# A change to a kernel

A Trainium2 kernel in Tile. Each change is traced through the code before it is run; then its result is given, and at the end why.

## The inputs

From the reference program:

~~~python
D_MODEL = 1024
BATCH = 1
SEQ = 512
DEPTH = 2
MEM_LEN = 256
EPS = 1e-6
NEG_INF = -1e30
FORCE_SCORE = 1e4
CONV_CH = 512
CONV_WIDTH = 31
NSA_HEADS = 8
NSA_KV_GROUPS = 2
NSA_HEAD_DIM = 64
CMP_BLOCK = 32
CMP_STRIDE = 16
CMP_HIDDEN = 256
SLC_BLOCK = 64
N_SELECT = 16
WINDOW = 512
NSA_QBLOCK = 64
MLA_HEADS = 4
Q_RANK = 384
KV_RANK = 256
QK_NOPE = 128
QK_ROPE = 64
V_DIM = 128
ROPE_THETA = 10000.0
ATTN_QBLOCK = 128
REL_BUCKETS = 32
REL_MAX_DIST = 128
XATTN_HEADS = 4
XATTN_HEAD_DIM = 128
FFN_HIDDEN = -(-8 * D_MODEL // (3 * 256)) * 256
IN_SIZES = (2 * CONV_CH, NSA_HEADS * NSA_HEAD_DIM, 6 * NSA_KV_GROUPS * NSA_HEAD_DIM, 3 * NSA_HEADS, Q_RANK, KV_RANK, QK_ROPE, 3 * D_MODEL)
IN_COLS = 2 * CONV_CH + NSA_HEADS * NSA_HEAD_DIM + 6 * NSA_KV_GROUPS * NSA_HEAD_DIM + 3 * NSA_HEADS + Q_RANK + KV_RANK + QK_ROPE + 3 * D_MODEL
kernel_name = 'hybrid_conformer_nsa_mla_block'
~~~

The reference program's inputs, by name, type and shape:

~~~text
x: float32 [1, 512, 1024]
mem: float32 [1, 256, 1024]
positions: int32 [1, 512]
rel_bias: float32 [32, 8]
norm_mix: float32 [2, 1024]
norm_xattn: float32 [2, 1024]
norm_mem: float32 [2, 1024]
norm_ffn: float32 [2, 1024]
norm_final: float32 [1024]
w_in: float32 [2, 1024, 6104]
conv_w: float32 [2, 31, 512]
conv_b: float32 [2, 512]
conv_ln_g: float32 [2, 512]
conv_ln_b: float32 [2, 512]
w_branch_conv: float32 [2, 512, 1024]
cmp_pos_k: float32 [2, 32, 64]
cmp_w1_k: float32 [2, 2048, 256]
cmp_b1_k: float32 [2, 256]
cmp_w2_k: float32 [2, 256, 64]
cmp_pos_v: float32 [2, 32, 64]
cmp_w1_v: float32 [2, 2048, 256]
cmp_b1_v: float32 [2, 256]
cmp_w2_v: float32 [2, 256, 64]
w_branch_nsa: float32 [2, 512, 1024]
mla_norm_q: float32 [2, 384]
mla_norm_kv: float32 [2, 256]
w_uq: float32 [2, 384, 768]
w_ukv: float32 [2, 256, 1024]
w_branch_mla: float32 [2, 512, 1024]
w_out: float32 [2, 1024, 1024]
w_xq: float32 [2, 1024, 512]
w_xkv: float32 [2, 1024, 1024]
w_xo: float32 [2, 512, 1024]
w_gate_up: float32 [2, 1024, 5632]
w_down: float32 [2, 2816, 1024]
~~~

## The kernel

This version passes the check below. Parts that the changes do not touch are left out, as marked.

~~~python
import math
from contextlib import ExitStack
import concourse.bass as bass
import concourse.tile as tile
from concourse import mybir
from concourse._compat import with_exitstack
F32 = mybir.dt.float32
F32R = mybir.dt.float32r
I32 = mybir.dt.int32
AF = mybir.ActivationFunctionType
OP = mybir.AluOpType
PSUM = bass.MemoryType.PSUM
DRAM = bass.MemoryType.DRAM
L = 2
T = 512
D = 1024
NT = T // 128
KD = D // 128
MEM = 256
EPS = 1e-6
NEG = -1e30
CH = 512
TAPS = 31
HEADS = 8
NCMP = 31
FFN = 2816
NBIAS = 640
Z_A, Z_B, Z_Q = 0, 512, 1024
Z_KC, Z_VC, Z_KS, Z_VS, Z_KW, Z_VW = 1536, 1664, 1792, 1920, 2048, 2176
Z_G, Z_CQ, Z_CKV, Z_KR = 2304, 2328, 2712, 2968
Z_M = 3032
def pieces(value, bits, n):
    out = []
    for _ in range(n - 1):
        e = math.frexp(value)[1]
        step = 2.0 ** (e - bits)
        part = math.floor(value / step) * step
        out.append(part)
        value -= part
    return out + [value]
@with_exitstack
def kernel_body(ctx, tc, x, mem, positions, rel_bias, norm_mix, norm_xattn, norm_mem, norm_ffn, norm_final,
# ... lines 43 to 45 left out
                      w_xq, w_xkv, w_xo, w_gate_up, w_down,
                      c_ident, c_flip, c_onehot, c_freq, out, dbg=None):
    nc = tc.nc
    cst = ctx.enter_context(tc.tile_pool(name="cst", bufs=1))
    sb = ctx.enter_context(tc.tile_pool(name="sb", bufs=1))
    ps = ctx.enter_context(tc.tile_pool(name="ps", bufs=1, space=PSUM))
    dr = ctx.enter_context(tc.tile_pool(name="dr", bufs=1, space=DRAM))
    BUFS = {"op": 32, "P": 6, "PTh": 2, "PTl": 2, "raw": 2, "wh": 3, "wl": 3, "o8": 2, "u": 2, "ca": 4, "BT": 1,
            "st": 16, "gB": 1, "vec": 1, "b1": 1, "h1": 2, "kc": 1, "vc": 1, "g24": 1}
    PBUFS = {"mm": 3, "pv": 1, "s": 2, "t": 2}
    def new(tag, shape=(128, 512), dt=F32, name=None):
        return sb.tile(list(shape), dt, name=name or tag, tag=tag, bufs=BUFS[tag])
    def bank(tag, name=None):
        return ps.tile([128, 512], F32, name=name or f"ps_{tag}", tag=tag, bufs=PBUFS[tag])
    def f(ap):
        return ap.bitcast(F32)
    def mm3(o, lh, ll, rh, rl, start, stop):
        nc.tensor.matmul(o, lh, rh, start=start, stop=False)
        nc.tensor.matmul(o, lh, rl, start=False, stop=False)
        nc.tensor.matmul(o, ll, rh, start=False, stop=stop)
    def hilo(hi, lo, src, scale=None):
        if scale is None:
            nc.scalar.copy(hi, src)
            nc.vector.tensor_tensor(lo, src, f(hi), op=OP.subtract)
        else:
            nc.scalar.activation(hi, src, AF.Copy, scale=scale)
            nc.vector.scalar_tensor_tensor(lo, src, scale, f(hi), op0=OP.mult, op1=OP.subtract)
    def load(parts):
        raw = new("raw", (128, 2048))
        for view, src in parts(raw):
            nc.sync.dma_start(view, src)
        return raw
    def unit(src, shape):
        n = math.prod(shape)
        h = new("wh", (128, 1024), F32R)
        l = new("wl", (128, 1024), F32R)
        names = " ".join("abc"[:len(shape)])
        kw = dict(zip("abc", shape))
        hv = h[:, :n].rearrange(f"p ({names}) -> p {names}", **kw) if len(shape) > 1 else h[:, :n]
        lv = l[:, :n].rearrange(f"p ({names}) -> p {names}", **kw) if len(shape) > 1 else l[:, :n]
        hilo(hv, lv, src)
        return hv, lv
    def fm_blocks(w, cols, kt):
        per = 2048 // (kt * 128)
        for i in range(0, len(cols), per):
            c = cols[i:i + per]
            n = len(c)
            def parts(raw):
                rv = raw[:, :kt * n * 128].rearrange("p (k c) -> p k c", k=kt)
                j = 0
                while j < n:
                    e = j + 1
                    while e < n and c[e] == c[e - 1] + 128:
                        e += 1
                    yield (rv[:, :, j * 128:e * 128],
                           w[:, c[j]:c[j] + (e - j) * 128].rearrange("(k p) c -> p k c", p=128))
                    j = e
            raw = load(parts)
            rv = raw[:, :kt * n * 128].rearrange("p (k c) -> p k c", k=kt)
            for j in range(n):
                yield unit(rv[:, :, j * 128:(j + 1) * 128], (kt, 128))
    def fm_gemm(o, wu, xs, kt, cols=((0, 512),)):
        wh, wl = wu
        for c0, c1 in cols:
            for k in range(kt):
                xh, xl = xs(k)
                mm3(o[:, c0:c1], wh[:, k, :], wl[:, k, :], xh[:, c0:c1], xl[:, c0:c1], k == 0, k == kt - 1)
    ident = cst.tile([128, 128], F32, name="ident")
    nc.scalar.dma_start(ident, c_ident)
    mhalf = cst.tile([128, 4], F32, name="mhalf")
    nc.vector.memset(mhalf, -0.5)
    zero1 = cst.tile([128, 1], F32, name="zero1")
    nc.vector.memset(zero1, 0.0)
    xd = dr.tile([T, D], F32, name="xd")
    bd = dr.tile([2, 128, 4, 512], F32, name="bd")
    vd = dr.tile([HEADS, NBIAS], F32, name="vd")
    hTh = cst.tile([128, KD, T], F32R, name="hTh")
    hTl = cst.tile([128, KD, T], F32R, name="hTl")
    def hx(k):
        return hTh[:, k, :], hTl[:, k, :]
    def rows_bcast(src, n):
        return bass.AP(tensor=src.tensor, offset=src.offset, ap=[[0, 128], [1, n]])
    def load_gain(vec):
        g = new("gB", (128, D))
        nc.scalar.dma_start(g, rows_bcast(vec, D))
        return g
    def rstd_of(ss, n):
        r = new("st", (128, 8), name="rs")
        if n == 2:
            nc.vector.scalar_tensor_tensor(r[:, 0:1], ss[:, 0:1], EPS, ss[:, 1:2], op0=OP.add, op1=OP.add)
        else:
            nc.vector.tensor_scalar(r[:, 0:1], ss[:, 0:1], EPS, None, op0=OP.add)
        nc.gpsimd.tensor_tensor(r[:, 1:2], r[:, 0:1], mhalf[:, 0:1], op=OP.pow)
        return r[:, 1:2]
    def norm_rows(halves, g):
        ss = new("st", (128, 8), name="ss")
# ... lines 142 to 149 left out
        return hn
    def turn(src, n):
        tp = bank("t")
        for c in range(n):
            nc.tensor.transpose(tp[:, c * 128:(c + 1) * 128], src[:, c * 128:(c + 1) * 128], ident)
        return tp
    def norm_to_hT(halves, g, t):
        for i, h in enumerate(norm_rows(halves, g)):
            tp = turn(h, 4).rearrange("p (k c) -> p k c", k=4)
            hilo(hTh[:, 4 * i:4 * i + 4, t * 128:(t + 1) * 128], hTl[:, 4 * i:4 * i + 4, t * 128:(t + 1) * 128], tp)
    def show(name, ap, view=None):
        if dbg is not None and name in dbg:
            dst = dbg[name] if view is None else view(dbg[name])
            nc.gpsimd.dma_start(dst, ap)
    cosT = cst.tile([128, NT, 32], F32, name="cosT")
    sinT = cst.tile([128, NT, 32], F32, name="sinT")
    nsinT = cst.tile([128, NT, 32], F32, name="nsinT")
    def rotary_tables():
        pi = cst.tile([128, NT], I32, name="pos_i")
        nc.scalar.dma_start(pi, positions.rearrange("o (t p) -> p (o t)", p=128))
        fq = cst.tile([128, 32], F32, name="freq")
        nc.scalar.dma_start(fq, c_freq)
        pf = cst.tile([128, NT], F32, name="pos_f")
        nc.vector.tensor_copy(pf, pi)
        a = new("P", name="ang")[:, 0:128].rearrange("p (t d) -> p t d", t=NT)
        k = new("P", name="turns")[:, 0:128].rearrange("p (t d) -> p t d", t=NT)
        for t in range(NT):
            nc.vector.tensor_scalar(a[:, t, :], fq, pf[:, t:t + 1], None, op0=OP.mult)
        magic = 1.5 * 2.0 ** 23
        for e in (17, 6, 0):
            period = 2.0 * math.pi * 2.0 ** e
            nc.vector.tensor_scalar(k, a, 1.0 / period, magic, op0=OP.mult, op1=OP.add)
            nc.vector.tensor_scalar(k, k, magic, None, op0=OP.subtract)
            for c in pieces(period, 11, 4):
                nc.vector.scalar_tensor_tensor(a, k, -c, a, op0=OP.mult, op1=OP.add)
        lim = 3.1415925
        nc.vector.tensor_scalar(a, a, lim, -lim, op0=OP.min, op1=OP.max)
        nc.scalar.activation(sinT, a, AF.Sin)
        nc.vector.tensor_scalar(nsinT, sinT, -1.0, None, op0=OP.mult)
        nc.vector.tensor_scalar(a, a, math.pi / 2, None, op0=OP.add)
        nc.vector.tensor_scalar(k, a, math.pi, -2.0 * math.pi, op0=OP.is_gt, op1=OP.mult)
        nc.vector.tensor_tensor(a, a, k, op=OP.add)
        nc.vector.tensor_scalar(a, a, lim, -lim, op0=OP.min, op1=OP.max)
        nc.scalar.activation(cosT, a, AF.Sin)
    def bias_tables():
        rb = new("st", (128, 8), name="rb")[0:33]
        nc.vector.memset(rb, NEG)
        nc.scalar.dma_start(rb[0:32], rel_bias)
        oh = new("gB", (128, D), name="oh")[0:33, 0:NBIAS]
        nc.scalar.dma_start(oh, c_onehot)
        flip = new("vec", (128, 256), name="flip")[:, 0:128]
        nc.scalar.dma_start(flip, c_flip)
        for c0, c1 in ((0, 512), (512, NBIAS)):
            v = bank("mm")
            nc.tensor.matmul(v[0:HEADS, 0:c1 - c0], rb, oh[:, c0:c1], start=True, stop=True)
            s = new("P", name="vs")
            nc.vector.tensor_copy(s[0:HEADS, 0:c1 - c0], v[0:HEADS, 0:c1 - c0])
            nc.scalar.dma_start(vd[:, c0:c1], s[0:HEADS, 0:c1 - c0])
        for h in range(HEADS):
            r = new("P", name="br")
            nc.sync.dma_start(r, bass.AP(tensor=vd.tensor, offset=vd.offset + h * NBIAS, ap=[[1, 128], [1, 512]]))
            b = bank("mm")
            nc.tensor.matmul(b, flip, r, start=True, stop=True)
            s = new("P", name="bs")
            nc.vector.tensor_copy(s, b)
            nc.scalar.dma_start(bd[h // 4, :, h % 4, :], s)
    seen = cst.tile([128, 1], F32, name="seen")
    nc.gpsimd.memset(seen, 1.0)
    nc.gpsimd.affine_select(out=seen, in_=seen, pattern=[[0, 1]], compare_op=OP.is_ge, fill=0.0, base=-31,
                            channel_multiplier=1)
    def tm_accs(tags):
        return [bank(tag) for tag in tags]
    def tm_gemm(accs, units, ks, kt, tail):
        units = list(units) if tail is None else units
        held = []
        i = 0
        def run(group, t):
            for k, wh, wl in group:
                xh, xl = ks(k)
                xh, xl = xh[:, t * 128:(t + 1) * 128], xl[:, t * 128:(t + 1) * 128]
                o = accs[t][:, 0:wh.shape[-1]]
                nc.tensor.matmul(o, xh, wh, start=k == 0, stop=False)
                nc.tensor.matmul(o, xh, wl, start=False, stop=False)
                nc.tensor.matmul(o, xl, wh, start=False, stop=k == kt - 1)
        total = None
        for group in units:
            held.append(group)
            if len(held) > tail:
                g = held.pop(0)
                for t in range(NT):
                    run(g, t)
        for t in range(NT):
            for g in held:
                run(g, t)
            yield t
    def stack_q(dst, src, odd, scale):
        a, b = (slice(64, 128), slice(0, 64)) if odd else (slice(0, 64), slice(64, 128))
        nc.scalar.activation(dst[a], src[a], AF.Copy, scale=scale)
        nc.vector.scalar_tensor_tensor(dst[b], src[a], scale, f(dst[a]), op0=OP.mult, op1=OP.subtract)
    def stack_k(da, db, src, second):
        r = slice(64, 128) if second else slice(0, 64)
        o = slice(0, 64) if second else slice(64, 128)
        nc.scalar.copy(da[r], src[r])
        nc.scalar.copy(da[o], src[r])
        nc.vector.tensor_tensor(db[r], src[r], f(da[r]), op=OP.subtract)
        nc.vector.tensor_tensor(db[o], src[r], f(da[r]), op=OP.subtract)
    def mix(l, x_src, g_mix, x_now):
        W = w_in[l]
        v1 = new("vec", (128, 256), name="v1")
        for m in range(4):
            nc.scalar.dma_start(v1[m * TAPS:(m + 1) * TAPS, 0:128], conv_w[l, :, m * 128:(m + 1) * 128])
        for i, vec in enumerate((conv_b, conv_ln_g, conv_ln_b)):
            nc.scalar.dma_start(v1[i * 4:i * 4 + 4, 128:256], vec[l].rearrange("(m p) -> m p", p=128))
        for i, vec in enumerate((cmp_pos_k, cmp_pos_v)):
            nc.scalar.dma_start(v1[12 + 16 * i:28 + 16 * i, 128:256], vec[l].rearrange("(k q) d -> k (q d)", q=2))
        gL = new("gB", (128, D), name="gL")
        nc.scalar.dma_start(gL[:, 0:384], rows_bcast(mla_norm_q[l], 384))
        nc.scalar.dma_start(gL[:, 384:640], rows_bcast(mla_norm_kv[l], 256))
        for t in range(NT):
            norm_to_hT(x_now(t), g_mix, t)
        show(f"hT{l}", f(hTh))
        if l == 0:
            rotary_tables()
        tv = bank("t")
        nc.tensor.transpose(tv[:, 0:124], v1[0:124, 0:128], ident[0:124, 0:124])
        nc.tensor.transpose(tv[:, 124:168], v1[0:44, 128:256], ident[0:44, 0:44])
        vT = cst.tile([128, 168], F32, name=f"vT{l}")
        nc.vector.tensor_scalar(vT[:, 0:124], tv[:, 0:124], 0.5, None, op0=OP.mult)
        nc.vector.tensor_copy(vT[:, 124:168], tv[:, 124:168])
        cw = vT[:, 0:124].rearrange("p (m j) -> p m j", m=4)
        cb, lg, lb = vT[:, 124:128], vT[:, 128:132], vT[:, 132:136]
        pos2 = [vT[:, 136:152], vT[:, 152:168]]
        g24 = new("g24", (128, NT, 24))
        cqT = [(new("op", dt=F32R), new("op", dt=F32R)) for _ in range(3)]
        krot = new("P", name="krot")
        def x_units(n, cols):
            w = sum(c1 - c0 for c0, c1 in cols)
            for k0 in range(0, KD, 4):
                def parts(raw):
                    rv = raw[:, :4 * w].rearrange("p (k c) -> p k c", k=4)
                    j = 0
                    for c0, c1 in cols:
                        yield (rv[:, :, j:j + c1 - c0],
                               W[k0 * 128:(k0 + 4) * 128, c0:c1].rearrange("(k p) c -> p k c", p=128))
                        j += c1 - c0
                rv = load(parts)[:, :4 * w].rearrange("p (k c) -> p k c", k=4)
                for k in range(0, 4, 2):
                    h, lo = unit(rv[:, k:k + 2, :], (2, w))
                    yield [(k0 + k + i, h[:, i, :], lo[:, i, :]) for i in range(2)]
        def latent(src, n, g, dst, t):
            ss = new("st", (128, 8), name="ss")
            cn = new("P", name="cn")
            nc.scalar.activation(cn[:, 0:n], src, AF.Square, scale=n ** -0.5, accum_out=ss[:, 0:1])
            r = rstd_of(ss, 1)
            nc.vector.scalar_tensor_tensor(cn[:, 0:n], src, r, g, op0=OP.mult, op1=OP.mult)
            tp = turn(cn, n // 128)
            for k in range(n // 128):
                s = slice(t * 128, (t + 1) * 128)
                hilo(dst[k][0][:, s], dst[k][1][:, s], tp[:, k * 128:(k + 1) * 128])
        def rope(dst, src, n, t):
            s4 = src.rearrange("p h (q d) -> p h q d", q=2)
            d4 = dst.rearrange("p h (q d) -> p h q d", q=2)
            tmp = new("P", name="rt")
            nc.vector.tensor_tensor(tmp[:, 0:n * 64].rearrange("p (h d) -> p h d", d=32),
                                    src.rearrange("p h (q d) -> p (h q) d", q=2),
                                    cosT[:, t, None, :].to_broadcast([128, 2 * n, 32]), op=OP.mult)
            nc.vector.tensor_tensor(d4[:, :, 0, :], s4[:, :, 1, :],
                                    nsinT[:, t, None, :].to_broadcast([128, n, 32]), op=OP.mult)
            nc.vector.tensor_tensor(d4[:, :, 1, :], s4[:, :, 0, :],
                                    sinT[:, t, None, :].to_broadcast([128, n, 32]), op=OP.mult)
            nc.vector.tensor_tensor(dst, dst, tmp[:, 0:n * 64].rearrange("p (h d) -> p h d", h=n), op=OP.add)
        accs = tm_accs(("mm", "mm", "mm", "pv"))
        for t in tm_gemm(accs, x_units(472, ((Z_G, Z_CKV), (Z_KR, Z_M))), hx, KD, 2):
            a = accs[t]
            nc.scalar.activation(g24[:, t, :], a[:, 0:24], AF.Tanh, scale=0.5)
            nc.vector.tensor_scalar(g24[:, t, :], g24[:, t, :], 1.0, 0.5, op0=OP.add, op1=OP.mult)
            rope(krot[:, t * 64:(t + 1) * 64].rearrange("p (h d) -> p h d", h=1),
                 a[:, 408:472].rearrange("p (h d) -> p h d", h=1), 1, t)
            latent(a[:, 24:408], 384, gL[:, 0:384], cqT, t)
        kpe = (new("op", dt=F32R), new("op", dt=F32R))
        tp = bank("t")
        for t in range(NT):
            nc.tensor.transpose(tp[0:64, t * 128:(t + 1) * 128], krot[:, t * 64:(t + 1) * 64], ident)
        stack_k(kpe[0], kpe[1], tp, False)
        ckvT = [(new("op", dt=F32R), new("op", dt=F32R)) for _ in range(2)]
        V = [[new("op", dt=F32R) for g in range(2)] for b in range(2)]
        Vv = [[V[b][g].rearrange("p (j c) -> p j c", j=4) for g in range(2)] for b in range(2)]
        accs = tm_accs(("mm", "mm", "mm", "pv"))
        for t in tm_gemm(accs, x_units(512, ((Z_VS, Z_KW), (Z_VW, Z_G), (Z_CKV, Z_KR))), hx, KD, 2):
            a = accs[t]
            for b in range(2):
                for g in range(2):
                    o = b * 128 + g * 64
                    hilo(Vv[b][g][:, t, 0:64], Vv[b][g][:, t, 64:128], a[:, o:o + 64])
            latent(a[:, 256:512], 256, gL[:, 384:640], ckvT, t)
        X = []
        K2 = [[None, None], [None, None]]
        Q2 = [None] * HEADS
        cols = [Z_KC, Z_VC, Z_KS, Z_KW] + [Z_Q + 128 * i for i in range(4)]
        for i, wu in enumerate(fm_blocks(W, cols, KD)):
            p = bank("mm")
            fm_gemm(p, wu, hx, KD)
            if i < 2:
                xt = new("o8", (128, 2, 16, 64), F32R, name="xt")
                for g in range(2):
                    xf = new("P", name="xf")
                    xv = xf[:, 0:496].rearrange("p (k c) -> p k c", k=16)
                    r = slice(g * 64, g * 64 + 64)
                    for q in range(2):
                        o = slice(q * 64, q * 64 + 64)
                        base = p[r]
                        view = bass.AP(tensor=base.tensor, offset=base.offset + q,
# ... lines 362 to 375 left out
        kc = new("kc", (128, 2, 2, 32), F32R)
        nc.vector.memset(f(kc), 0.0)
        vc = new("vc", (32, 2, 128), F32R)
        nc.vector.memset(f(vc), 0.0)
        def w2_parts(w, reps):
            def parts(raw):
                rv = raw[:, :reps * 128].rearrange("p (k r c) -> p k r c", k=2, r=reps)
                for r in range(reps):
                    yield rv[:, :, r, :], w.rearrange("(k p) c -> p k c", p=128)
            return parts
        for i, (w1, xt) in enumerate(((cmp_w1_k[l], X[0]), (cmp_w1_v[l], X[1]))):
            p = bank("mm")
            n = 2 * NCMP
            for k0 in range(0, 16, 8):
                raw = load(lambda raw: [(raw.rearrange("p (k c) -> p k c", k=8),
                                         w1[k0 * 128:(k0 + 8) * 128, :].rearrange("(k p) c -> p k c", p=128))])
                rv = raw.rearrange("p (k c) -> p k c", k=8)
                for k1 in range(0, 8, 4):
                    wh, wl = unit(rv[:, k1:k1 + 4, :], (4, 256))
                    for k2 in range(4):
                        k = k0 + k1 + k2
                        mm3(p[0:n, 0:256], xt[:, 0, k, 0:n], xt[:, 1, k, 0:n], wh[:, k2, :], wl[:, k2, :],
                            k == 0, k == 15)
            b1 = new("b1", (64, 256))
            vec = (cmp_b1_k, cmp_b1_v)[i]
            nc.scalar.dma_start(b1, bass.AP(tensor=vec.tensor, offset=vec[l].offset, ap=[[0, 64], [1, 256]]))
            h1 = new("h1", (64, 256))
            u = new("h1", (64, 256), name="gu")
            nc.vector.tensor_tensor(h1[0:n], p[0:n, 0:256], b1[0:n], op=OP.add)
            nc.vector.tensor_tensor(u[0:n], h1[0:n], h1[0:n], op=OP.mult)
            nc.vector.tensor_scalar(u[0:n], u[0:n], 0.044715, 1.0, op0=OP.mult, op1=OP.add)
            nc.vector.tensor_tensor(u[0:n], u[0:n], h1[0:n], op=OP.mult)
            nc.scalar.activation(u[0:n], u[0:n], AF.Tanh, scale=math.sqrt(2.0 / math.pi))
            nc.vector.scalar_tensor_tensor(h1[0:n], u[0:n], 1.0, h1[0:n], op0=OP.add, op1=OP.mult)
            tp = bank("t")
            for k in range(2):
                nc.tensor.transpose(tp[:, k * 64:k * 64 + n], h1[0:n, k * 128:(k + 1) * 128], ident[0:n, 0:n])
            hT = new("h1", (128, 2, 2, 64), F32R, name="h1T")
            tv = tp[:, 0:128].rearrange("p (k c) -> p k c", k=2)[:, :, 0:n]
            hilo(hT[:, 0, :, 0:n], hT[:, 1, :, 0:n], tv, 0.5)
            if i == 0:
                raw2 = load(w2_parts(cmp_w2_k[l], 2))
                w2k = unit(raw2[:, 0:256].rearrange("p (k c) -> p k c", k=2), (2, 128))
                o = bank("mm")
                for k in range(2):
                    mm3(o[:, 0:n], w2k[0][:, k, :], w2k[1][:, k, :], hT[:, 0, k, 0:n], hT[:, 1, k, 0:n],
                        k == 0, k == 1)
                ov = o[:, 0:n].rearrange("p (g c) -> p g c", g=2)
                hilo(kc[:, 0, :, 0:NCMP], kc[:, 1, :, 0:NCMP], ov)
            else:
                raw2 = load(w2_parts(cmp_w2_v[l], 1))
                w2v = unit(raw2[:, 0:128].rearrange("p (k c) -> p k c", k=2), (2, 64))
                o = bank("mm")
                for g in range(2):
                    c = slice(g * NCMP, (g + 1) * NCMP)
                    for k in range(2):
                        mm3(o[0:NCMP, g * 64:(g + 1) * 64], hT[:, 0, k, c], hT[:, 1, k, c], w2v[0][:, k, :],
                            w2v[1][:, k, :], k == 0, k == 1)
                ov = o[0:NCMP, 0:128].rearrange("p (g c) -> p g c", g=2)
                hilo(vc[0:NCMP, :, 0:64], vc[0:NCMP, :, 64:128], ov)
        if l == 0:
            bias_tables()
        o_nsa = new("o8", (128, 4, T), name="o_nsa")
        for g in range(2):
            BT = new("BT", (128, 4, 512))
            nc.sync.dma_start(BT, bd[g])
            for i in range(NT):
                n = (i + 1) * 128
                q = slice(i * 128, (i + 1) * 128)
                pv = bank("pv")
                gates = g24[:, i, g * 12:(g + 1) * 12].rearrange("p (h b) -> p h b", b=3)
                first = True
                nb = 8 * (i + 1) - 1
                S = bank("s")
# ... lines 450 to 453 left out
                A = new("P", name="Pc")
# ... lines 455 to 478 left out
                for b in range(2):
# ... lines 480 to 482 left out
                    P = []
                    for h in range(4):
                        S = bank("s")
# ... lines 486 to 515 left out
        for m in range(4):
# ... lines 517 to 526 left out
            us.append(u)
            c = new("ca", name="ca")
            us[m] = (u, c)
            tc.cur_priority += 100000
            nc.vector.tensor_scalar(c, u[:, 0:T], cw[:, m, 0:1], cb[:, m:m + 1], op0=OP.mult, op1=OP.add)
            for j in range(1, TAPS):
                nc.vector.scalar_tensor_tensor(c, u[:, j:j + T], cw[:, m, j:j + 1], c, op0=OP.mult, op1=OP.add)
            tc.cur_priority -= 100000
        kn = [None] * 4
        Vm = [None] * NT
        raw = load(lambda raw: [(raw.rearrange("p (k c) -> p k c", k=2),
                                 w_ukv[l].rearrange("(k p) c -> p k c", p=128))])
        rv = raw.rearrange("p (k h c) -> p k h c", k=2, h=4)
        wkh = new("wh", (128, 1024), F32R), new("wl", (128, 1024), F32R)
        wvh = new("wh", (128, 1024), F32R), new("wl", (128, 1024), F32R)
        for k in range(2):
            for w, c0 in ((wkh, 0), (wvh, 128)):
                hilo(w[0][:, k * 512:(k + 1) * 512].rearrange("p (h c) -> p h c", h=4),
                     w[1][:, k * 512:(k + 1) * 512].rearrange("p (h c) -> p h c", h=4), rv[:, k, :, c0:c0 + 128])
        for h in range(4):
            p = bank("mm")
            for k in range(2):
                c = slice(k * 512 + h * 128, k * 512 + (h + 1) * 128)
                mm3(p, wkh[0][:, c], wkh[1][:, c], ckvT[k][0], ckvT[k][1], k == 0, k == 1)
            kn[h] = (new("op", dt=F32R), new("op", dt=F32R))
            hilo(kn[h][0], kn[h][1], p)
        for t in range(NT):
            p = bank("mm")
            s = slice(t * 128, (t + 1) * 128)
            for k in range(2):
                c = slice(k * 512, (k + 1) * 512)
                mm3(p, ckvT[k][0][:, s], ckvT[k][1][:, s], wvh[0][:, c], wvh[1][:, c], k == 0, k == 1)
            Vm[t] = (new("op", dt=F32R), new("op", dt=F32R))
            hilo(Vm[t][0], Vm[t][1], p)
        wq = w_uq[l].rearrange("(k p) (h c) -> p k h c", p=128, h=4)
        raw = load(lambda raw: [(raw[:, k * 256:(k + 1) * 256].rearrange("p (h c) -> p h c", h=4),
                                 wq[:, k, :, 128:192]) for k in range(3)])
        wp = unit(raw[:, 0:768].rearrange("p (k c) -> p k c", k=3), (3, 256))
        qrot = []
        for t in range(NT):
            p = bank("mm")
            s = slice(t * 128, (t + 1) * 128)
            for k in range(3):
                mm3(p[:, 0:256], cqT[k][0][:, s], cqT[k][1][:, s], wp[0][:, k, :], wp[1][:, k, :], k == 0, k == 2)
            qr = new("P", name="qr")
            rope(qr[:, 0:256].rearrange("p (h d) -> p h d", h=4), p[:, 0:256].rearrange("p (h d) -> p h d", h=4), 4, t)
            qrot.append(qr)
        qpe = [None] * 4
        for m in range(2):
            tp = bank("t")
            for t in range(NT):
                nc.tensor.transpose(tp[:, t * 128:(t + 1) * 128], qrot[t][:, m * 128:(m + 1) * 128], ident)
            for o in range(2):
                qpe[2 * m + o] = new("op", dt=F32R)
                stack_q(qpe[2 * m + o], tp, o == 1, 1.0)
        qn = [None] * 4
        for h0 in range(0, 4, 2):
# ... lines 584 to 586 left out
            for h in range(h0, h0 + 2):
                p = bank("mm")
                c = slice((h - h0) * 128, (h - h0 + 1) * 128)
                for k in range(3):
                    mm3(p, wn[0][:, k, c], wn[1][:, k, c], cqT[k][0], cqT[k][1], k == 0, k == 2)
                qn[h] = (new("op", dt=F32R), new("op", dt=F32R))
                hilo(qn[h][0], qn[h][1], p)
        sc = (128 + 64) ** -0.5
        o_mla = new("o8", (128, 4, T), name="o_mla")
        mask = new("BT", (128, 4, 512), name="mask")[:, 0, :]
        nc.gpsimd.memset(mask, 0.0)
        nc.gpsimd.affine_select(out=mask, in_=mask, pattern=[[-1, 512]], compare_op=OP.is_ge, fill=NEG, base=384,
                                channel_multiplier=1)
        for h in range(4):
            P = []
            for i in range(NT):
                n = (i + 1) * 128
                q = slice(i * 128, (i + 1) * 128)
                S = bank("s")
                o = S[:, 0:n]
                nc.tensor.matmul(o, qn[h][0][:, q], kn[h][0][:, 0:n], start=True, stop=False)
                nc.tensor.matmul(o, qn[h][0][:, q], kn[h][1][:, 0:n], start=False, stop=False)
                nc.tensor.matmul(o, qn[h][1][:, q], kn[h][0][:, 0:n], start=False, stop=False)
                nc.tensor.matmul(o, qpe[h][:, q], kpe[0][:, 0:n], start=False, stop=False)
                nc.tensor.matmul(o, qpe[h][:, q], kpe[1][:, 0:n], start=False, stop=True)
                p = new("P")
                s = new("st", (128, 8), name="s1")
                nc.vector.tensor_tensor_reduce(out=p[:, 0:n], in0=o, in1=mask[:, 512 - n:512], scale=-sc,
                                               scalar=-NEG, op0=OP.add, op1=OP.min, accum_out=s[:, 0:1])
                nc.scalar.activation(p[:, 0:n], p[:, 0:n], AF.Exp, bias=s[:, 0:1], scale=-1.0, accum_out=s[:, 1:2])
                nc.vector.reciprocal(s[:, 2:3], s[:, 1:2])
                nc.scalar.activation(p[:, 0:n], p[:, 0:n], AF.Copy, scale=s[:, 2:3])
                P.append(p)
            pv = bank("pv")
            for j in range(NT):
                tp = bank("t")
# ... lines 623 to 631 left out
        def split4(src):
            r = []
            for k in range(4):
                r.append((new("op", dt=F32R), new("op", dt=F32R)))
                hilo(r[k][0], r[k][1], src[:, k, :])
            return r
        def gates_of(b):
            for wu in fm_blocks(W, [Z_M + b * D + 128 * m for m in range(KD)], KD):
                p = bank("mm")
                fm_gemm(p, wu, hx, KD)
                yield p
# ... lines 643 to 665 left out
        cn = []
# ... lines 667 to 714 left out
    def row_units(w, kt):
        for k0 in range(0, kt, 2):
            raw = load(lambda raw: [(raw.rearrange("p (k c) -> p k c", k=2),
                                     w[k0 * 128:(k0 + 2) * 128, :].rearrange("(k p) c -> p k c", p=128))])
            for k in range(2):
                h, lo = unit(raw[:, k * 1024:(k + 1) * 1024], (1024,))
                yield k0 + k, h, lo
    def residual(acts, kt, w, xs, after, tail=2):
        tags = ("t", "t", "s", "s", "mm", "mm", "mm", "pv")
        accs = [bank(tag) for tag in tags]
        held = []
        def run(group, t):
            for c in range(2):
                for k, wh, wl in group:
                    xh, xl = acts(k)
                    s = slice(t * 128, (t + 1) * 128)
                    o = accs[2 * t + c]
                    r = slice(c * 512, (c + 1) * 512)
                    nc.tensor.matmul(o, xh[:, s], wh[:, r], start=k == 0, stop=False)
                    nc.tensor.matmul(o, xh[:, s], wl[:, r], start=False, stop=False)
                    nc.tensor.matmul(o, xl[:, s], wh[:, r], start=False, stop=k == kt - 1)
# ... lines 736 to 746 left out
    def load_x(src):
        xs = []
        for t in range(NT):
            hs = []
            for c in range(2):
                h = new("op", name="x")
                nc.sync.dma_start(h, src[t * 128:(t + 1) * 128, c * 512:(c + 1) * 512])
                hs.append(h)
            xs.append(hs)
        return xs
# ... lines 757 to 760 left out
    for l in range(L):
# ... lines 762 to 776 left out
        def mx(k):
            return [w[:, (k % 2) * 256:(k % 2 + 1) * 256] for w in mT[k // 2]]
# ... lines 779 to 782 left out
        for h, wu in enumerate(fm_blocks(w_xkv[l], [128 * h for h in range(4)], KD)):
# ... lines 784 to 806 left out
        for wu in fm_blocks(w_xq[l], [128 * h for h in range(4)], KD):
# ... lines 808 to 812 left out
        sc = 128 ** -0.5
        ox = []
        for m in range(2):
            P = []
            for i in range(NT):
                q = slice(i * 128, (i + 1) * 128)
                S = bank("s")
# ... lines 820 to 837 left out
            for o in range(2):
# ... lines 839 to 849 left out
                ox.append((new("op", dt=F32R, name="ox"), new("op", dt=F32R, name="ox")))
                hilo(ox[h][0], ox[h][1], pv)
        residual(lambda k: ox[k], 4, w_xo[l], xs, lambda t: norm_to_hT(xs[t], g_f, t))
        show(f"xx{l}_0", xs[0][0])
        last = l == L - 1
        g_next = load_gain(norm_final if last else norm_mix[l + 1])
        act = []
        homes = ["op"] * 12 + ["o8"] * 4 + ["BT"] * 2 + ["ca"] * 2 + ["PT"] * 2
        shared = {}
        def act_slots(m):
            home = homes[m]
            if home == "PT":
                return new("PTh", dt=F32R, name="ah"), new("PTl", dt=F32R, name="al")
            if home in ("o8", "BT"):
                i = shared.setdefault(home, [None, 0])
                r = []
                for _ in range(2):
                    if i[0] is None:
                        i[0], i[1] = new(home, (128, 4, 512), F32R, name="a4"), 0
                    r.append(i[0][:, i[1], :])
                    i[1] += 1
                    if i[1] == 4:
                        i[0] = None
                return r
            return new(home, dt=F32R, name="ah"), new(home, dt=F32R, name="al")
        cols = []
# ... lines 876 to 878 left out
        for i, wu in enumerate(fm_blocks(w_gate_up[l], cols, KD)):
# ... lines 880 to 893 left out
            def after(t):
                for c in range(2):
                    nc.scalar.dma_start(xd[t * 128:(t + 1) * 128, c * 512:(c + 1) * 512], xs[t][c])
        else:
            def after(t):
                for c, h in enumerate(norm_rows(xs[t], g_next)):
                    nc.sync.dma_start(out[0, t * 128:(t + 1) * 128, c * 512:(c + 1) * 512], h)
# ... lines 901 to 903 left out
_INS = ['x', 'mem', 'positions', 'rel_bias', 'norm_mix', 'norm_xattn', 'norm_mem', 'norm_ffn', 'norm_final',
# ... lines 905 to 908 left out
_OUTS = [((1, T, D), 'float32')]
# ... lines 910 to 928 left out
def kernel(**inputs):
# ... lines 930 to 937 left out
    for name, a in given.items():
        a = _np.ascontiguousarray(a)
        arrays[f"in_{name}_dram"] = a
        args.append(nc.dram_tensor(f"in_{name}_dram", a.shape, _mybir.dt.from_np(a.dtype), kind="ExternalInput").ap())
    for i, (shape, dtype) in enumerate(_OUTS):
        dt = _mybir.dt.from_np(_np.dtype(dtype))
        args.append(nc.dram_tensor(f"out_{i}_dram", shape, dt, kind="ExternalOutput").ap())
# ... lines 945 to 949 left out
~~~

## The check

Each version is built for the chip and then run in the instruction-level simulator with its race detector on. The run must end, and the outputs must be finite and agree with the reference within bounds. A version can fail by a data race, a semaphore race, a deadlock, NaN or inf, wrong values, a read of memory that it has not written, or a refusal by the build. The simulator fills memory that was never written with NaN and refuses most reads of bytes that still belong to an earlier tile. Tile gives a tile its slot at its first write; tiles of one tag take their slots in the order in which the code first writes them, while other ready work may be reordered; a deadlock over slots is found when the kernel is built.

## Change 1, to the kernel above

~~~diff
--- before.py
+++ after.py
@@ -50,8 +50,8 @@
     sb = ctx.enter_context(tc.tile_pool(name="sb", bufs=1))
     ps = ctx.enter_context(tc.tile_pool(name="ps", bufs=1, space=PSUM))
     dr = ctx.enter_context(tc.tile_pool(name="dr", bufs=1, space=DRAM))
-    BUFS = {"op": 32, "P": 6, "PTh": 2, "PTl": 2, "raw": 2, "wh": 3, "wl": 3, "o8": 2, "u": 2, "ca": 4, "BT": 1,
-            "st": 16, "gB": 1, "vec": 1, "b1": 1, "h1": 2, "kc": 1, "vc": 1, "g24": 1}
+    BUFS = {"op": 28, "P": 6, "PTh": 2, "PTl": 2, "raw": 2, "wh": 3, "wl": 3, "o8": 2, "u": 2, "ca": 4, "BT": 1,
+            "st": 16, "gB": 1, "vec": 1, "b1": 1, "h1": 2, "kc": 1, "vc": 1, "g24": 1, "w2": 1, "rt": 2, "sq": 3, "rst": 1, "qr": 4}
     PBUFS = {"mm": 3, "pv": 1, "s": 2, "t": 2}
     def new(tag, shape=(128, 512), dt=F32, name=None):
         return sb.tile(list(shape), dt, name=name or tag, tag=tag, bufs=BUFS[tag])
@@ -85,6 +85,12 @@
         lv = l[:, :n].rearrange(f"p ({names}) -> p {names}", **kw) if len(shape) > 1 else l[:, :n]
         hilo(hv, lv, src)
         return hv, lv
+    def unit2(src, shape):
+        n = math.prod(shape)
+        w = new("w2", (128, 2, 256), F32R)
+        v = [w[:, i, :n].rearrange("p (a b) -> p a b", a=shape[0]) for i in range(2)]
+        hilo(v[0], v[1], src)
+        return v
     def fm_blocks(w, cols, kt):
         per = 2048 // (kt * 128)
         for i in range(0, len(cols), per):
@@ -112,7 +118,9 @@
                 mm3(o[:, c0:c1], wh[:, k, :], wl[:, k, :], xh[:, c0:c1], xl[:, c0:c1], k == 0, k == kt - 1)
     ident = cst.tile([128, 128], F32, name="ident")
     nc.scalar.dma_start(ident, c_ident)
-    mhalf = cst.tile([128, 4], F32, name="mhalf")
+    ones = cst.tile([128, 128], F32, name="ones")
+    nc.vector.memset(ones, 1.0)
+    mhalf = cst.tile([128, 8], F32, name="mhalf")
     nc.vector.memset(mhalf, -0.5)
     zero1 = cst.tile([128, 1], F32, name="zero1")
     nc.vector.memset(zero1, 0.0)
@@ -195,22 +203,22 @@
         rb = new("st", (128, 8), name="rb")[0:33]
         nc.vector.memset(rb, NEG)
         nc.scalar.dma_start(rb[0:32], rel_bias)
-        oh = new("gB", (128, D), name="oh")[0:33, 0:NBIAS]
-        nc.scalar.dma_start(oh, c_onehot)
         flip = new("vec", (128, 256), name="flip")[:, 0:128]
         nc.scalar.dma_start(flip, c_flip)
         for c0, c1 in ((0, 512), (512, NBIAS)):
-            v = bank("mm")
-            nc.tensor.matmul(v[0:HEADS, 0:c1 - c0], rb, oh[:, c0:c1], start=True, stop=True)
-            s = new("P", name="vs")
+            oh = new("ca", name="oh")
+            nc.scalar.dma_start(oh[0:33, 0:c1 - c0], c_onehot[:, c0:c1])
+            v = bank("s")
+            nc.tensor.matmul(v[0:HEADS, 0:c1 - c0], rb, oh[0:33, 0:c1 - c0], start=True, stop=True)
+            s = new("ca", name="vs")
             nc.vector.tensor_copy(s[0:HEADS, 0:c1 - c0], v[0:HEADS, 0:c1 - c0])
             nc.scalar.dma_start(vd[:, c0:c1], s[0:HEADS, 0:c1 - c0])
         for h in range(HEADS):
-            r = new("P", name="br")
-            nc.sync.dma_start(r, bass.AP(tensor=vd.tensor, offset=vd.offset + h * NBIAS, ap=[[1, 128], [1, 512]]))
-            b = bank("mm")
+            r = new("ca", name="br")
+            nc.scalar.dma_start(r, bass.AP(tensor=vd.tensor, offset=vd.offset + h * NBIAS, ap=[[1, 128], [1, 512]]))
+            b = bank("s")
             nc.tensor.matmul(b, flip, r, start=True, stop=True)
-            s = new("P", name="bs")
+            s = new("ca", name="bs")
             nc.vector.tensor_copy(s, b)
             nc.scalar.dma_start(bd[h // 4, :, h % 4, :], s)
     seen = cst.tile([128, 1], F32, name="seen")
@@ -262,26 +270,28 @@
             nc.scalar.dma_start(v1[i * 4:i * 4 + 4, 128:256], vec[l].rearrange("(m p) -> m p", p=128))
         for i, vec in enumerate((cmp_pos_k, cmp_pos_v)):
             nc.scalar.dma_start(v1[12 + 16 * i:28 + 16 * i, 128:256], vec[l].rearrange("(k q) d -> k (q d)", q=2))
-        gL = new("gB", (128, D), name="gL")
-        nc.scalar.dma_start(gL[:, 0:384], rows_bcast(mla_norm_q[l], 384))
-        nc.scalar.dma_start(gL[:, 384:640], rows_bcast(mla_norm_kv[l], 256))
+        nc.scalar.dma_start(v1[44:47, 128:256], mla_norm_q[l].rearrange("(k p) -> k p", p=128))
+        nc.scalar.dma_start(v1[47:49, 128:256], mla_norm_kv[l].rearrange("(k p) -> k p", p=128))
         for t in range(NT):
             norm_to_hT(x_now(t), g_mix, t)
         show(f"hT{l}", f(hTh))
         if l == 0:
             rotary_tables()
+            bias_tables()
         tv = bank("t")
         nc.tensor.transpose(tv[:, 0:124], v1[0:124, 0:128], ident[0:124, 0:124])
-        nc.tensor.transpose(tv[:, 124:168], v1[0:44, 128:256], ident[0:44, 0:44])
-        vT = cst.tile([128, 168], F32, name=f"vT{l}")
+        nc.tensor.transpose(tv[:, 124:173], v1[0:49, 128:256], ident[0:49, 0:49])
+        vT = cst.tile([128, 176], F32, name=f"vT{l}")
         nc.vector.tensor_scalar(vT[:, 0:124], tv[:, 0:124], 0.5, None, op0=OP.mult)
-        nc.vector.tensor_copy(vT[:, 124:168], tv[:, 124:168])
+        nc.vector.tensor_copy(vT[:, 124:173], tv[:, 124:173])
         cw = vT[:, 0:124].rearrange("p (m j) -> p m j", m=4)
         cb, lg, lb = vT[:, 124:128], vT[:, 128:132], vT[:, 132:136]
         pos2 = [vT[:, 136:152], vT[:, 152:168]]
+        gl = vT[:, 168:173]
         g24 = new("g24", (128, NT, 24))
-        cqT = [(new("op", dt=F32R), new("op", dt=F32R)) for _ in range(3)]
         krot = new("P", name="krot")
+        V = [[new("op", dt=F32R) for g in range(2)] for b in range(2)]
+        Vv = [[V[b][g].rearrange("p (j c) -> p j c", j=4) for g in range(2)] for b in range(2)]
         def x_units(n, cols):
             w = sum(c1 - c0 for c0, c1 in cols)
             for k0 in range(0, KD, 4):
@@ -296,20 +306,10 @@
                 for k in range(0, 4, 2):
                     h, lo = unit(rv[:, k:k + 2, :], (2, w))
                     yield [(k0 + k + i, h[:, i, :], lo[:, i, :]) for i in range(2)]
-        def latent(src, n, g, dst, t):
-            ss = new("st", (128, 8), name="ss")
-            cn = new("P", name="cn")
-            nc.scalar.activation(cn[:, 0:n], src, AF.Square, scale=n ** -0.5, accum_out=ss[:, 0:1])
-            r = rstd_of(ss, 1)
-            nc.vector.scalar_tensor_tensor(cn[:, 0:n], src, r, g, op0=OP.mult, op1=OP.mult)
-            tp = turn(cn, n // 128)
-            for k in range(n // 128):
-                s = slice(t * 128, (t + 1) * 128)
-                hilo(dst[k][0][:, s], dst[k][1][:, s], tp[:, k * 128:(k + 1) * 128])
         def rope(dst, src, n, t):
             s4 = src.rearrange("p h (q d) -> p h q d", q=2)
             d4 = dst.rearrange("p h (q d) -> p h q d", q=2)
-            tmp = new("P", name="rt")
+            tmp = new("rt", (128, 256))
             nc.vector.tensor_tensor(tmp[:, 0:n * 64].rearrange("p (h d) -> p h d", d=32),
                                     src.rearrange("p h (q d) -> p (h q) d", q=2),
                                     cosT[:, t, None, :].to_broadcast([128, 2 * n, 32]), op=OP.mult)
@@ -319,34 +319,28 @@
                                     sinT[:, t, None, :].to_broadcast([128, n, 32]), op=OP.mult)
             nc.vector.tensor_tensor(dst, dst, tmp[:, 0:n * 64].rearrange("p (h d) -> p h d", h=n), op=OP.add)
         accs = tm_accs(("mm", "mm", "mm", "pv"))
-        for t in tm_gemm(accs, x_units(472, ((Z_G, Z_CKV), (Z_KR, Z_M))), hx, KD, 2):
+        for t in tm_gemm(accs, x_units(344, ((Z_VS, Z_KW), (Z_VW, Z_CQ), (Z_KR, Z_M))), hx, KD, 2):
             a = accs[t]
-            nc.scalar.activation(g24[:, t, :], a[:, 0:24], AF.Tanh, scale=0.5)
+            nc.scalar.activation(g24[:, t, :], a[:, 256:280], AF.Tanh, scale=0.5)
             nc.vector.tensor_scalar(g24[:, t, :], g24[:, t, :], 1.0, 0.5, op0=OP.add, op1=OP.mult)
+            for b in range(2):
+                for g in range(2):
+                    o = b * 128 + g * 64
+                    hilo(Vv[b][g][:, t, 0:64], Vv[b][g][:, t, 64:128], a[:, o:o + 64])
             rope(krot[:, t * 64:(t + 1) * 64].rearrange("p (h d) -> p h d", h=1),
-                 a[:, 408:472].rearrange("p (h d) -> p h d", h=1), 1, t)
-            latent(a[:, 24:408], 384, gL[:, 0:384], cqT, t)
+                 a[:, 280:344].rearrange("p (h d) -> p h d", h=1), 1, t)
         kpe = (new("op", dt=F32R), new("op", dt=F32R))
         tp = bank("t")
         for t in range(NT):
             nc.tensor.transpose(tp[0:64, t * 128:(t + 1) * 128], krot[:, t * 64:(t + 1) * 64], ident)
         stack_k(kpe[0], kpe[1], tp, False)
-        ckvT = [(new("op", dt=F32R), new("op", dt=F32R)) for _ in range(2)]
-        V = [[new("op", dt=F32R) for g in range(2)] for b in range(2)]
-        Vv = [[V[b][g].rearrange("p (j c) -> p j c", j=4) for g in range(2)] for b in range(2)]
-        accs = tm_accs(("mm", "mm", "mm", "pv"))
-        for t in tm_gemm(accs, x_units(512, ((Z_VS, Z_KW), (Z_VW, Z_G), (Z_CKV, Z_KR))), hx, KD, 2):
-            a = accs[t]
-            for b in range(2):
-                for g in range(2):
-                    o = b * 128 + g * 64
-                    hilo(Vv[b][g][:, t, 0:64], Vv[b][g][:, t, 64:128], a[:, o:o + 64])
-            latent(a[:, 256:512], 256, gL[:, 384:640], ckvT, t)
         X = []
         K2 = [[None, None], [None, None]]
         Q2 = [None] * HEADS
         cols = [Z_KC, Z_VC, Z_KS, Z_KW] + [Z_Q + 128 * i for i in range(4)]
-        for i, wu in enumerate(fm_blocks(W, cols, KD)):
+        blocks = fm_blocks(W, cols, KD)
+        def nsa_block(i):
+            wu = next(blocks)
             p = bank("mm")
             fm_gemm(p, wu, hx, KD)
             if i < 2:
@@ -383,9 +377,11 @@
                 for r in range(reps):
                     yield rv[:, :, r, :], w.rearrange("(k p) c -> p k c", p=128)
             return parts
-        for i, (w1, xt) in enumerate(((cmp_w1_k[l], X[0]), (cmp_w1_v[l], X[1]))):
+        n = 2 * NCMP
+        def compress_in(i):
+            w1 = (cmp_w1_k[l], cmp_w1_v[l])[i]
+            xt = X[i]
             p = bank("mm")
-            n = 2 * NCMP
             for k0 in range(0, 16, 8):
                 raw = load(lambda raw: [(raw.rearrange("p (k c) -> p k c", k=8),
                                          w1[k0 * 128:(k0 + 8) * 128, :].rearrange("(k p) c -> p k c", p=128))])
@@ -396,6 +392,8 @@
                         k = k0 + k1 + k2
                         mm3(p[0:n, 0:256], xt[:, 0, k, 0:n], xt[:, 1, k, 0:n], wh[:, k2, :], wl[:, k2, :],
                             k == 0, k == 15)
+            return p
+        def compress_out(i, p):
             b1 = new("b1", (64, 256))
             vec = (cmp_b1_k, cmp_b1_v)[i]
             nc.scalar.dma_start(b1, bass.AP(tensor=vec.tensor, offset=vec[l].offset, ap=[[0, 64], [1, 256]]))
@@ -415,8 +413,8 @@
             hilo(hT[:, 0, :, 0:n], hT[:, 1, :, 0:n], tv, 0.5)
             if i == 0:
                 raw2 = load(w2_parts(cmp_w2_k[l], 2))
-                w2k = unit(raw2[:, 0:256].rearrange("p (k c) -> p k c", k=2), (2, 128))
-                o = bank("mm")
+                w2k = unit2(raw2[:, 0:256].rearrange("p (k c) -> p k c", k=2), (2, 128))
+                o = bank("s")
                 for k in range(2):
                     mm3(o[:, 0:n], w2k[0][:, k, :], w2k[1][:, k, :], hT[:, 0, k, 0:n], hT[:, 1, k, 0:n],
                         k == 0, k == 1)
@@ -424,8 +422,8 @@
                 hilo(kc[:, 0, :, 0:NCMP], kc[:, 1, :, 0:NCMP], ov)
             else:
                 raw2 = load(w2_parts(cmp_w2_v[l], 1))
-                w2v = unit(raw2[:, 0:128].rearrange("p (k c) -> p k c", k=2), (2, 64))
-                o = bank("mm")
+                w2v = unit2(raw2[:, 0:128].rearrange("p (k c) -> p k c", k=2), (2, 64))
+                o = bank("s")
                 for g in range(2):
                     c = slice(g * NCMP, (g + 1) * NCMP)
                     for k in range(2):
@@ -433,8 +431,14 @@
                             w2v[1][:, k, :], k == 0, k == 1)
                 ov = o[0:NCMP, 0:128].rearrange("p (g c) -> p g c", g=2)
                 hilo(vc[0:NCMP, :, 0:64], vc[0:NCMP, :, 64:128], ov)
-        if l == 0:
-            bias_tables()
+        nsa_block(0)
+        nsa_block(1)
+        c0 = compress_in(0)
+        c1 = compress_in(1)
+        for i in range(2, 8):
+            nsa_block(i)
+        compress_out(0, c0)
+        compress_out(1, c1)
         o_nsa = new("o8", (128, 4, T), name="o_nsa")
         for g in range(2):
             BT = new("BT", (128, 4, 512))
@@ -532,6 +536,38 @@
             for j in range(1, TAPS):
                 nc.vector.scalar_tensor_tensor(c, u[:, j:j + T], cw[:, m, j:j + 1], c, op0=OP.mult, op1=OP.add)
             tc.cur_priority -= 100000
+        lat = []
+        sq = []
+        for i, wu in enumerate(fm_blocks(W, [Z_CQ, Z_CQ + 128, Z_CQ + 256, Z_CKV, Z_CKV + 128], KD)):
+            p = bank("mm")
+            fm_gemm(p, wu, hx, KD)
+            q = new("sq", name="sq")
+            nc.scalar.activation(q, p, AF.Square, scale=(384 if i < 3 else 256) ** -0.5)
+            sq.append(q)
+            lat.append((new("op", dt=F32R), new("op", dt=F32R)))
+            hilo(lat[i][0], lat[i][1], p, gl[:, i:i + 1])
+            if i in (2, 4):
+                if i == 2:
+                    means = bank("mm")
+                for t in range(NT):
+                    o = means[:, (i > 2) * 4 + t:(i > 2) * 4 + t + 1]
+                    for k, q in enumerate(sq):
+                        nc.tensor.matmul(o, q[:, t * 128:(t + 1) * 128], ones[:, 0:1], start=k == 0,
+                                         stop=k == len(sq) - 1)
+                sq = []
+        cqT, ckvT = lat[:3], lat[3:]
+        rst = new("rst", (128, 16))
+        nc.vector.tensor_scalar(rst[:, 8:16], means[:, 0:8], EPS, None, op0=OP.add)
+        nc.gpsimd.tensor_tensor(rst[:, 0:8], rst[:, 8:16], mhalf, op=OP.pow)
+        sc = (128 + 64) ** -0.5
+        nc.vector.tensor_scalar(rst[:, 8:12], rst[:, 0:4], -sc, None, op0=OP.mult)
+        dg = new("sq", name="dg")
+        for t in range(NT):
+            nc.vector.tensor_scalar(dg[:, t * 128:(t + 1) * 128], ident, rst[:, 4 + t:5 + t], None, op0=OP.mult)
+        p = bank("mm")
+        nc.tensor.matmul(p, ones, dg, start=True, stop=True)
+        rk = new("sq", name="rk")
+        nc.scalar.copy(rk, p)
         kn = [None] * 4
         Vm = [None] * NT
         raw = load(lambda raw: [(raw.rearrange("p (k c) -> p k c", k=2),
@@ -549,7 +585,9 @@
                 c = slice(k * 512 + h * 128, k * 512 + (h + 1) * 128)
                 mm3(p, wkh[0][:, c], wkh[1][:, c], ckvT[k][0], ckvT[k][1], k == 0, k == 1)
             kn[h] = (new("op", dt=F32R), new("op", dt=F32R))
-            hilo(kn[h][0], kn[h][1], p)
+            kf = new("sq", name="kf")
+            nc.vector.tensor_tensor(kf, p, rk, op=OP.mult)
+            hilo(kn[h][0], kn[h][1], kf)
         for t in range(NT):
             p = bank("mm")
             s = slice(t * 128, (t + 1) * 128)
@@ -557,7 +595,7 @@
                 c = slice(k * 512, (k + 1) * 512)
                 mm3(p, ckvT[k][0][:, s], ckvT[k][1][:, s], wvh[0][:, c], wvh[1][:, c], k == 0, k == 1)
             Vm[t] = (new("op", dt=F32R), new("op", dt=F32R))
-            hilo(Vm[t][0], Vm[t][1], p)
+            hilo(Vm[t][0], Vm[t][1], p, rst[:, 4 + t:5 + t])
         wq = w_uq[l].rearrange("(k p) (h c) -> p k h c", p=128, h=4)
         raw = load(lambda raw: [(raw[:, k * 256:(k + 1) * 256].rearrange("p (h c) -> p h c", h=4),
                                  wq[:, k, :, 128:192]) for k in range(3)])
@@ -568,12 +606,12 @@
             s = slice(t * 128, (t + 1) * 128)
             for k in range(3):
                 mm3(p[:, 0:256], cqT[k][0][:, s], cqT[k][1][:, s], wp[0][:, k, :], wp[1][:, k, :], k == 0, k == 2)
-            qr = new("P", name="qr")
+            qr = new("qr", (128, 256))
             rope(qr[:, 0:256].rearrange("p (h d) -> p h d", h=4), p[:, 0:256].rearrange("p (h d) -> p h d", h=4), 4, t)
             qrot.append(qr)
         qpe = [None] * 4
         for m in range(2):
-            tp = bank("t")
+            tp = bank("mm")
             for t in range(NT):
                 nc.tensor.transpose(tp[:, t * 128:(t + 1) * 128], qrot[t][:, m * 128:(m + 1) * 128], ident)
             for o in range(2):
@@ -591,7 +629,6 @@
                     mm3(p, wn[0][:, k, c], wn[1][:, k, c], cqT[k][0], cqT[k][1], k == 0, k == 2)
                 qn[h] = (new("op", dt=F32R), new("op", dt=F32R))
                 hilo(qn[h][0], qn[h][1], p)
-        sc = (128 + 64) ** -0.5
         o_mla = new("o8", (128, 4, T), name="o_mla")
         mask = new("BT", (128, 4, 512), name="mask")[:, 0, :]
         nc.gpsimd.memset(mask, 0.0)
@@ -611,7 +648,8 @@
                 nc.tensor.matmul(o, qpe[h][:, q], kpe[1][:, 0:n], start=False, stop=True)
                 p = new("P")
                 s = new("st", (128, 8), name="s1")
-                nc.vector.tensor_tensor_reduce(out=p[:, 0:n], in0=o, in1=mask[:, 512 - n:512], scale=-sc,
+                nc.vector.tensor_tensor_reduce(out=p[:, 0:n], in0=o, in1=mask[:, 512 - n:512],
+                                               scale=rst[:, 8 + i:9 + i],
                                                scalar=-NEG, op0=OP.add, op1=OP.min, accum_out=s[:, 0:1])
                 nc.scalar.activation(p[:, 0:n], p[:, 0:n], AF.Exp, bias=s[:, 0:1], scale=-1.0, accum_out=s[:, 1:2])
                 nc.vector.reciprocal(s[:, 2:3], s[:, 1:2])
~~~

### Trace

1. Hunks in order.
   - BUFS: "op" goes from 32 to 28. New tags are "w2" 1, "rt" 2, "sq" 3, "rst" 1 and "qr" 4.
   - `unit2` is added on "w2", shape (128, 2, 256).
   - `ones` [128,128] is added, and `mhalf` widens to 8 columns.
   - `bias_tables` moves to tag "ca" and banks "s", and runs earlier.
   - The MLA gains go into v1 rows 44:49, and vT widens to 176. `gL` is removed.
   - V is allocated early and `latent` is removed. The first GEMM covers 344 columns and the second is removed.
   - The NSA blocks and the compression become closures, called interleaved.
   - Feature-major latents are added, with sums of squares by matmul, then `rst`, `dg` and `rk`.
   - `kf` scales kn, and Vm is scaled by `rst`.
   - `qr` gets its own tag, and the qpe transposes use "mm".
   - The MLA reduce takes `scale=rst[:, 8 + i:9 + i]`.

2. Is `unit2` in bounds? For k the shape is (2,128), so n = 256 of 256 columns. For v it is (2,64), so n = 128. `hilo(v[0], v[1], src)` writes both halves before `mm3` reads them. This fits.

3. Does `bias_tables` still write before its readers? `oh[0:33, 0:c1 - c0]` is filled by DMA before the matmul reads the same slice. The last trip has width 128. `vd` is written by scalar DMAs and read by a scalar DMA. The skill page on DMA says one queue does not order them, but Tile tracks the RAW on `vd` and emits the wait. `bd` is written for all eight heads before `dma_start(BT, bd[g])`. "ca" has 4 slots and each trip needs two, so slots recycle. Closed by Tile's dependence on the DRAM tiles.

4. Gains: v1 rows 44:47 hold three rows of 128 and rows 47:49 hold two. The transpose of `v1[0:49, 128:256]` gives columns 124:173. The gains start at 124+44 = 168, and `gl = vT[:, 168:173]` matches. Rows 12 to 43 still hold the positional vectors.

5. First GEMM columns: Z_VS to Z_KW is 128, Z_VW to Z_CQ is 2176 to 2328 or 152, and Z_KR to Z_M is 64. The sum is 344. V takes 0:256, gates 256:280, and rope 280:344. The raw load is 4*344 = 1376 of 2048, and a unit is 2*344 = 688 of 1024. These agree.

6. Does the interleaving lock the "mm" banks? c0 and c1 hold two of the three, and `nsa_block(2..7)` rotates through the third. `compress_out` uses "s" and "t". The closure's `n` is 62 when called, since the later `n = (i + 1) * 128` comes after both calls. No cycle appears.

7. Latent statistics: "sq" has 3 slots. i = 0, 1, 2 fill them, the means matmuls read all three, and i = 3, 4 reuse them. `means` holds one "mm" bank while the other two rotate. Do its groups clear each other? Column 0 takes k = 0, 1, 2 before column 1 starts, and columns 4 to 7 start after 0 to 3 ended. The skill page on PSUM says `first_mm` clears bits, not data, so finished columns keep their values. All eight are written before `means[:, 0:8]` is read.

8. Normalisation: `rst[:, 0:4]` is rstd for cq and `rst[:, 4:8]` for ckv. `rst[:, 8:12]` is rewritten as -sc times the cq rstd after pow has read 8:16. `ones` times `dg` broadcasts the ckv rstd along tokens, so kn = p*rk is right. Vm is token-major and takes `rst[:, 4 + t]`. The query rstd is per row i and multiplies all of S, matching qn and qpe both unscaled. GpSimd touches only SBUF. The arithmetic holds. Whether the builder takes a tensor as `scale` of `tensor_tensor_reduce` is not shown; the Trainium skill does not say.

9. Does SBUF still fit? Bytes per partition before the change, from printed shapes:
   - op 65536, P 12288, PTh+PTl 8192 (the act shape), raw 16384, wh+wl 24576: 126976.
   - o8 16384, u at least 2*2168 = 4336 (`u[:, j:j + T]` up to 542 columns), ca 8192, BT 8192: 164080.
   - st 512, gB 4096, vec 1024, b1 1024, h1 2048, kc 512, vc 1024, g24 384: 174704.
   - hTh+hTl 32768, ident 512, three rotary tables 1536: 209520.
   - Small constants, about 288, and vT 2*672 = 1344: 211152.

   The skill page on SBUF gives 224 KiB less 16 KiB of descriptor scratch, 208 KiB = 212992. The passing code has about 1.8 KiB to spare.

10. After the change: op falls by 8192. Added are w2 2048, rt 2*1024 = 2048, sq 3*2048 = 6144, qr 4*1024 = 4096, ones 512, rst 64 and vT 64, which is 14976. `mhalf` stays within its padding. The net is +6784, giving 217936, about 4.9 KiB over 212992. "gB" keeps 4096 since `load_gain` still asks for (128, D). If both vT tiles shared one slot through a default tag, only about 700 would come off. Left-out lines can only add tags or widen them. The sum stays over the limit.

11. Can 28 "op" slots hold the feed-forward stage? `homes` gives "op" to 12 activation indices, so 24 tiles. `load_x` puts xs in 8 more, read by `after(t)`. That is 32 live at once, exactly the old count, against 28 now. Could an early residual matmul free one? An activation is released only after its t = 2 and 3 matmuls, whose accs are "mm" banks first written after all the gate/up "mm" banks. Those in turn wait for evacuation into "P" tiles, which are held until their activation tiles have slots. The residual's own evacuation is partly left out; a cycle over slots is possible, but this count alone does not show one.

12. Weighing: no race or numerical fault was found in steps 2 to 8. Two build-time concerns stand: the pools' total over the 208 KiB (step 10) and a possible slot cycle on "op" (step 11). The space total depends only on tile sizes and not on any schedule, so it is expected to be met first. The slot cycle is the runner-up if usable space is larger than 208 KiB. The forecast is a refusal by the build for lack of SBUF.

Verdict before the run: the build refuses it (chance of passing: 4 in 100).

### Result

The version was refused by the build.

~~~text
ValueError: Not enough space for pool "sb" with 176.6875 kb per partition, max_allocated=0 in MemoryType.SB. There was 171.6875 kb per partition left
  Pool allocated at kernel.py:50
  line 984, in kernel: kernel_body(tc, *args)
~~~

## Trying a fix

Step 10 found it: pool "sb" asks 176.6875 kb, 171.6875 are left, 5 kb short. The live "op" tiles, among them MLA's qn, need "op" 32 again, so 13 kb must go: "sq" and "qr" share "P", "w2" shares "gB", "rt" shares "vec", freeing 14.

~~~diff
--- before.py
+++ after.py
@@ -51,6 +51,6 @@
     ps = ctx.enter_context(tc.tile_pool(name="ps", bufs=1, space=PSUM))
     dr = ctx.enter_context(tc.tile_pool(name="dr", bufs=1, space=DRAM))
-    BUFS = {"op": 28, "P": 6, "PTh": 2, "PTl": 2, "raw": 2, "wh": 3, "wl": 3, "o8": 2, "u": 2, "ca": 4, "BT": 1,
-            "st": 16, "gB": 1, "vec": 1, "b1": 1, "h1": 2, "kc": 1, "vc": 1, "g24": 1, "w2": 1, "rt": 2, "sq": 3, "rst": 1, "qr": 4}
+    BUFS = {"op": 32, "P": 6, "PTh": 2, "PTl": 2, "raw": 2, "wh": 3, "wl": 3, "o8": 2, "u": 2, "ca": 4, "BT": 1,
+            "st": 16, "gB": 1, "vec": 1, "b1": 1, "h1": 2, "kc": 1, "vc": 1, "g24": 1, "rst": 1}
     PBUFS = {"mm": 3, "pv": 1, "s": 2, "t": 2}
     def new(tag, shape=(128, 512), dt=F32, name=None):
@@ -88,5 +88,5 @@
     def unit2(src, shape):
         n = math.prod(shape)
-        w = new("w2", (128, 2, 256), F32R)
+        w = new("gB", (128, 2, 256), F32R, name="w2")
         v = [w[:, i, :n].rearrange("p (a b) -> p a b", a=shape[0]) for i in range(2)]
         hilo(v[0], v[1], src)
@@ -310,5 +310,5 @@
             s4 = src.rearrange("p h (q d) -> p h q d", q=2)
             d4 = dst.rearrange("p h (q d) -> p h q d", q=2)
-            tmp = new("rt", (128, 256))
+            tmp = new("vec", (128, 256), name="rt")
             nc.vector.tensor_tensor(tmp[:, 0:n * 64].rearrange("p (h d) -> p h d", d=32),
                                     src.rearrange("p h (q d) -> p (h q) d", q=2),
@@ -542,5 +542,5 @@
             p = bank("mm")
             fm_gemm(p, wu, hx, KD)
-            q = new("sq", name="sq")
+            q = new("P", name="sq")
             nc.scalar.activation(q, p, AF.Square, scale=(384 if i < 3 else 256) ** -0.5)
             sq.append(q)
@@ -562,10 +562,10 @@
         sc = (128 + 64) ** -0.5
         nc.vector.tensor_scalar(rst[:, 8:12], rst[:, 0:4], -sc, None, op0=OP.mult)
-        dg = new("sq", name="dg")
+        dg = new("P", name="dg")
         for t in range(NT):
             nc.vector.tensor_scalar(dg[:, t * 128:(t + 1) * 128], ident, rst[:, 4 + t:5 + t], None, op0=OP.mult)
         p = bank("mm")
         nc.tensor.matmul(p, ones, dg, start=True, stop=True)
-        rk = new("sq", name="rk")
+        rk = new("P", name="rk")
         nc.scalar.copy(rk, p)
         kn = [None] * 4
@@ -586,5 +586,5 @@
                 mm3(p, wkh[0][:, c], wkh[1][:, c], ckvT[k][0], ckvT[k][1], k == 0, k == 1)
             kn[h] = (new("op", dt=F32R), new("op", dt=F32R))
-            kf = new("sq", name="kf")
+            kf = new("P", name="kf")
             nc.vector.tensor_tensor(kf, p, rk, op=OP.mult)
             hilo(kn[h][0], kn[h][1], kf)
@@ -607,5 +607,5 @@
             for k in range(3):
                 mm3(p[:, 0:256], cqT[k][0][:, s], cqT[k][1][:, s], wp[0][:, k, :], wp[1][:, k, :], k == 0, k == 2)
-            qr = new("qr", (128, 256))
+            qr = new("P", name="qr")
             rope(qr[:, 0:256].rearrange("p (h d) -> p h d", h=4), p[:, 0:256].rearrange("p (h d) -> p h d", h=4), 4, t)
             qrot.append(qr)
~~~

The pool falls to 170.6875 kb, 1 kb inside the limit, and "op" has its passing count. "P" holds at most three latent tiles or four qr at once, under six. In "gB" the gain is done before w2; in "vec" v1 and flip are done before rt. The risks are a left-out tile holding one of these slots, and the tensor passed as `scale`, which the refusal hid. A pass is more likely than not. Chance of passing: 70 in 100.

The patched version passed the check.

The run confirms that the patched version fits and that `scale=rst[:, 8 + i:9 + i]` is accepted; it was not run on a chip. No run tested 28 "op" slots alone. The try's "MLA's qn, need "op" 32" overstates: 28 tiles are held before `qn[0]`, so qn needs over 28. "at most three latent tiles" is the need; six slots may hold more. Given up: the cut of "op" to 28, the latents' and `qr`'s separation from "P", `w2`'s own slot, and `rt`'s own two slots.

## Why change 1 failed

The deciding rule is the message's: a pool must fit in the space left, and each tag costs its slot count times its largest tile. By `BUFS` and the printed shapes, the cut to "op" saves 8192 bytes, while the new tags add 14400, so the pool grows by 6208. `ones` and the wider vT tiles take another 576 from the space, counting one slot for each vT tile as steps 9 and 10 do. Before the change `qr` and `rt` took turns in "P", and the compression weights in "wh" and "wl". The patched version shares slots again; of the new tags only "rst" keeps a slot of its own.

On a chip. The build refuses this version, so no program exists and nothing reaches a chip.

The trace in hindsight. Steps 9 and 10 decided it. Their "sb" part comes to 180912 bytes, 16 short of the pool's 180928. The 16 bytes fit padding of the two "u" tiles, which step 9 gave only as "at least". Two numbers are off. Step 10's "about 4.9 KiB over" is 4944 bytes, 4.83 KiB, and the message gives 5 KiB. Step 9's "about 1.8 KiB to spare" is too high: adding the 576 bytes back to 175808 leaves 176384 for a pool of 174720, so 1664 bytes, about 1.6 KiB, were spare. Step 11 also misnames a bank: `tags` gives t = 3 one "mm" bank and the "pv" bank, so not all the late accumulators are "mm" banks. Widths of "u" and PTh/PTl rested on left-out lines, and the message bears their sum out. The pass settles step 8's doubt: the builder takes a tensor as `scale`. The slot cycle of step 11 was not run, because the space refusal came first; its count of 24 activation tiles plus 8 `xs` tiles against 28 does not by itself show one. The patched version has 32 "op" slots and does not have it.

To carry over. When a change adds pool tags or constants to a kernel, add up slots times the largest tile in bytes for every tag and compare the sum with the space left, because a cut to one tag may not pay for the new ones. Check too that the reduced tag still covers its largest set of live tiles.
